# A change to a kernel

A Trainium2 kernel in Tile. Each change is traced through the code before it is run; then its result is given, and at the end why.

## The inputs

From the reference program:

~~~python
D_MODEL = 1024
BATCH = 1
SEQ = 1024
DEPTH = 1
MIX_WIDTH = D_MODEL
SSM_WIDTH = MIX_WIDTH // 2
CONV_WIDTH = MIX_WIDTH - SSM_WIDTH
SSM_GROUP = 16
SSM_N_GROUPS = SSM_WIDTH // SSM_GROUP
SSM_STATE = 64
CONV_HEAD_DIM = 64
CONV_N_HEADS = CONV_WIDTH // CONV_HEAD_DIM
CONV_K = 3
DT_MIN = 0.001
DT_MAX = 0.1
EPS = 1e-6
IN_COLS = 2 * SSM_WIDTH + 4 * CONV_WIDTH
kernel_name = "hybrid_s5_shortconv_parallel_heads"
_drawn_inputs = setup_inputs
def setup_inputs(seed: int = 0) -> dict:
    key = jax.random.key(seed)
    ks = jax.random.split(key, 20)
    f32 = jnp.float32
    x = jax.random.normal(ks[0], (BATCH, SEQ, D_MODEL), f32)
    norm_gain = 1.0 + 0.02 * jax.random.normal(ks[1], (DEPTH, D_MODEL), f32)
    w_in = jax.random.normal(ks[2], (DEPTH, D_MODEL, IN_COLS), f32) * D_MODEL ** -0.5
    n = jnp.arange(SSM_STATE, dtype=f32)
    ssm_a_re = -0.5 + 0.01 * jax.random.normal(ks[3], (DEPTH, SSM_N_GROUPS, SSM_STATE), f32)
    ssm_a_im = math.pi * n + 0.01 * jax.random.normal(ks[4], (DEPTH, SSM_N_GROUPS, SSM_STATE), f32)
    ssm_log_dt = jax.random.uniform(ks[5], (DEPTH, SSM_N_GROUPS), f32,
                                    math.log(DT_MIN), math.log(DT_MAX))
    bscale = (2.0 * SSM_GROUP) ** -0.5
    ssm_b_re = jax.random.normal(ks[6], (DEPTH, SSM_N_GROUPS, SSM_STATE, SSM_GROUP), f32) * bscale
    ssm_b_im = jax.random.normal(ks[7], (DEPTH, SSM_N_GROUPS, SSM_STATE, SSM_GROUP), f32) * bscale
    cscale = (2.0 * SSM_STATE) ** -0.5
    ssm_c_re = jax.random.normal(ks[8], (DEPTH, SSM_N_GROUPS, SSM_GROUP, SSM_STATE), f32) * cscale
    ssm_c_im = jax.random.normal(ks[9], (DEPTH, SSM_N_GROUPS, SSM_GROUP, SSM_STATE), f32) * cscale
    ssm_d = 1.0 + 0.1 * jax.random.normal(ks[10], (DEPTH, SSM_N_GROUPS, SSM_GROUP), f32)
    w_glu = jax.random.normal(ks[11], (DEPTH, SSM_WIDTH, SSM_WIDTH), f32) * SSM_WIDTH ** -0.5
    b_glu = 0.01 * jax.random.normal(ks[12], (DEPTH, SSM_WIDTH), f32)
    conv_w = jax.random.normal(ks[13], (DEPTH, CONV_K, CONV_WIDTH), f32) * CONV_K ** -0.5
    w_out = jax.random.normal(ks[14], (DEPTH, MIX_WIDTH, D_MODEL), f32) * MIX_WIDTH ** -0.5
    final_norm_gain = 1.0 + 0.02 * jax.random.normal(ks[15], (D_MODEL,), f32)
    return {"x": x, "norm_gain": norm_gain, "w_in": w_in,
            "ssm_a_re": ssm_a_re, "ssm_a_im": ssm_a_im, "ssm_log_dt": ssm_log_dt,
            "ssm_b_re": ssm_b_re, "ssm_b_im": ssm_b_im,
            "ssm_c_re": ssm_c_re, "ssm_c_im": ssm_c_im, "ssm_d": ssm_d,
            "w_glu": w_glu, "b_glu": b_glu, "conv_w": conv_w, "w_out": w_out,
            "final_norm_gain": final_norm_gain}
def setup_inputs(seed=0):
    import zlib
    import numpy as np
    out = dict(_drawn_inputs(seed))
    spreads = {}
    factors = {'norm_gain': 3.255,
     'ssm_a_re': 64.0,
     'ssm_a_im': 47.432,
     'ssm_log_dt': 48.88,
     'ssm_b_re': 64.0,
     'ssm_b_im': 64.0,
     'ssm_c_re': 64.0,
     'ssm_c_im': 64.0,
     'ssm_d': 3.412,
     'b_glu': 200.0,
     'final_norm_gain': 23.222}
    for name, (base, spread) in spreads.items():
        noise = np.random.default_rng([zlib.crc32(name.encode()), seed]).standard_normal(out[name].shape)
        drawn = base * np.exp(spread * noise) if base else spread * noise
        out[name] = __import__('jax').numpy.asarray(drawn.astype(out[name].dtype))
    for name, factor in factors.items():
        out[name] = (out[name] * factor).astype(out[name].dtype)
    return out
~~~

## The kernel

This version passes the check below.

~~~python
import itertools
import math
from contextlib import ExitStack
import concourse.bass as bass
import concourse.tile as tile
from concourse import mybir
from concourse._compat import with_exitstack
from concourse.masks import make_identity
F32 = mybir.dt.float32
F32R = mybir.dt.float32r
I32 = mybir.dt.int32
AF = mybir.ActivationFunctionType
ALU = mybir.AluOpType
MUL, ADD, SUB = ALU.mult, ALU.add, ALU.subtract
PSUM = bass.MemoryType.PSUM
DRAM = bass.MemoryType.DRAM
P = 128
D = 1024
L = 1024
T = 8
C = L // T
KT = D // P
NB = 4
G = 8
NG = 32
H = 16
S = 64
EPS = 1e-6
WARM = 34
ORDER = ("p0 0 1 m0 q0 i0 2 p1 3 4 o0 5 m1 q1 i1 6 p2 7 8 o1 z0 m2 q2 i2 9 p3 z1 10 o2 z2 m3 q3 i3 11 z3 12 13 o3 14 z4 15 "
         "z6 z5 z7")
MAGIC = 12582912.0
LOG2E = 1.4426950408889634
def _bits(v, n):
    m, e = math.frexp(v)
    return math.ldexp(round(m * (1 << n)), e - n)
def _parts(v, n, count):
    out = []
    for _ in range(count - 1):
        p = _bits(v, n)
        out.append(p)
        v -= p
    out.append(v)
    return out
@with_exitstack
def hybrid_kernel(ctx: ExitStack, tc, x, norm_gain, w_in, a_re, a_im, log_dt, b_re, b_im,
                  c_re, c_im, d_skip, w_glu, b_glu, conv_w, w_out, final_gain, out):
    nc = tc.nc
    V, A, Q, PE = nc.vector, nc.scalar, nc.gpsimd, nc.tensor
    const = ctx.enter_context(tc.tile_pool(name="const", bufs=1))
    big = ctx.enter_context(tc.tile_pool(name="big", bufs=1))
    wst = ctx.enter_context(tc.tile_pool(name="wst", bufs=2))
    dram = ctx.enter_context(tc.tile_pool(name="dram", bufs=1, space=DRAM))
    pmm = ctx.enter_context(tc.tile_pool(name="pmm", bufs=4, space=PSUM))
    psm = ctx.enter_context(tc.tile_pool(name="psm", bufs=4, space=PSUM))
    x_ci = x[0].rearrange("(c i) d -> c i d", i=T)
    out_ci = out[0].rearrange("(c i) d -> c i d", i=T)
    w_in_k = w_in[0].rearrange("(k p) n -> p k n", p=P)
    ident = const.tile([P, P], F32, name="ident")
    make_identity(nc, ident)
    sgn = const.tile([P, 1], F32, name="sgn")
    V.memset(sgn[0:S], 1.0)
    V.memset(sgn[S:P], -1.0)
    nsgn = const.tile([P, 1], F32, name="nsgn")
    V.memset(nsgn[0:S], -1.0)
    V.memset(nsgn[S:P], 1.0)
    xh = [big.tile([P, KT, 512], F32R, tag=f"xh{k}", name=f"xh{k}") for k in range(2)]
    xl = [big.tile([P, KT, 512], F32R, tag=f"xl{k}", name=f"xl{k}") for k in range(2)]
    def rsqrt_steps(parts):
        vh, y, t = (const.tile([P, 1], F32, tag=f"rs_{q}", name=f"{q}_{rsqrt_steps.n}", bufs=4) for q in ("vh", "y", "t"))
        rsqrt_steps.n += 1
        ops = [lambda: V.tensor_scalar(vh, parts[0], 0.5 / D, 0.5 * EPS, MUL, ADD)]
        for part in parts[1:]:
            ops.append(lambda part=part: V.scalar_tensor_tensor(vh, part, 0.5 / D, vh, MUL, ADD))
        ops.append(lambda: V.tensor_scalar(y.bitcast(I32), vh.bitcast(I32), -0.5, 1593268703.0, MUL, ADD))
        for _ in range(3):
            ops.append(lambda: V.scalar_tensor_tensor(t, y, vh, y, MUL, MUL))
            ops.append(lambda: V.scalar_tensor_tensor(y, t, 1.5, y, SUB, MUL, reverse0=True))
        return ops, y
    rsqrt_steps.n = 0
    def split(hi, lo, src, eng=None):
        A.copy(hi, src)
        (eng or V).tensor_tensor(lo, src, hi.bitcast(F32), SUB)
    def load_raw(c0, nm):
        wr = wst.tile([P, KT, P], F32, tag="wr", name=f"wr{nm}", bufs=2)
        nc.sync.dma_start(wr, w_in_k[:, :, c0:c0 + P])
        return wr
    def split_w(wr, nm, perm=False):
        wh = wst.tile([P, KT, P], F32R, tag="wh", name=f"wh{nm}", bufs=3)
        wl = wst.tile([P, KT, P], F32R, tag="wl", name=f"wl{nm}", bufs=3)
        if perm:
            hv, lv = (w.rearrange("p k (h g) -> p k h g", g=G) for w in (wh, wl))
            split(hv, lv, wr.rearrange("p k (g h) -> p k h g", h=H))
        else:
            split(wh, wl, wr)
        return wh, wl
    def load_w(c0, nm, perm=False):
        with tc.high_priority():
            return split_w(load_raw(c0, nm), nm, perm)
    cvp = tc.alloc_tile_pool(name="cvp", bufs=1, side="right")
    pst = tc.alloc_tile_pool(name="pstage", bufs=1, side="right")
    xw = tc.alloc_tile_pool(name="xw", bufs=1, side="right")
    par = tc.alloc_tile_pool(name="par", bufs=1)
    xpool = tc.alloc_tile_pool(name="xstage", bufs=8)
    cb = big.tile([2 * NG, 3 * S * H], F32, tag="cy", name="cb")
    cb = cb.rearrange("g (r p h) -> g r p h", h=H, r=3)
    craw = pst.tile([NG, 2, H, S], F32, name="craw")
    lam_r = pst.tile([NG, 2, 2, S], F32, name="lam_r")
    ldt = pst.tile([P, NG], F32, name="ldt")
    d_r = pst.tile([NG, H], F32, name="d_r")
    rows = pst.tile([12, P], F32, name="rows")
    rowb = pst.tile([NB, P], F32, name="rowb")
    g1r = pst.tile([KT, P], F32, name="g1r")
    g1 = const.tile([P, KT], F32, name="g1")
    x_t = [xpool.tile([P, D], F32, tag="x", name=f"x{i}") for i in range(T)]
    def halves(i):
        return (slice(0, D // 2), slice(D // 2, D)) if i < 2 else (slice(0, D),)
    def load_x(i):
        for c in halves(i):
            nc.sync.dma_start(x_t[i][:, c], x_ci[:, i, c])
    raw = []
    load_x(0)
    nc.sync.dma_start(g1r, norm_gain[0].rearrange("(k p) -> k p", p=P))
    for i in (1, "w", "w", 2, 3, 4, "w", 5, 6, 7):
        if i == "w":
            raw.append(load_raw(len(raw) * P, f"u{len(raw)}"))
        else:
            load_x(i)
    for d in range(2):
        nc.sync.dma_start(lam_r[:, 0, d, :], a_re[0])
        nc.sync.dma_start(lam_r[:, 1, d, :], a_im[0])
    nc.sync.dma_start(ldt, log_dt[0].partition_broadcast(P))
    nc.sync.dma_start(d_r, d_skip[0])
    nc.sync.dma_start(rows, conv_w[0].rearrange("k (b p) -> (k b) p", p=P))
    nc.sync.dma_start(rowb, b_glu[0].rearrange("(b p) -> b p", p=P))
    rowp = pst.tile([NB, P], F32, name="rowp")
    Q.tensor_copy(rowp.rearrange("b (h g) -> b h g", g=G), rowb.rearrange("b (g h) -> b h g", h=H))
    nc.sync.dma_start(craw[:, 0], c_re[0])
    nc.sync.dma_start(craw[:, 1], c_im[0])
    for k, src in enumerate((b_re, b_im, b_re)):
        nc.sync.dma_start(cb[NG:2 * NG, k], src[0])
        A.copy(cb[0:NG, k], craw[:, k % 2].rearrange("g h p -> g p h"))
    pw = pmm.tile([P, P], F32, tag="mm", name="ps_warm")
    for n in range(WARM):
        PE.transpose(pw, ident, ident)
    ps = pmm.tile([P, KT], F32, tag="mm", name="ps_g1")
    PE.transpose(ps, g1r, ident[0:KT, 0:KT])
    V.tensor_copy(g1, ps)
    sums = {}
    def square(i):
        ss = const.tile([P, 2], F32, tag="ss", name=f"ss{i}", bufs=4)
        sq = big.tile([P, D], F32, tag="ys2", name=f"sq{i}")
        sums[i] = []
        for k, c in enumerate(halves(i)):
            A.activation(sq[:, c], x_t[i][:, c], AF.Square, accum_out=ss[:, k:k + 1])
            sums[i].append(ss[:, k:k + 1])
    def norm(*tiles):
        todo = [rsqrt_steps(sums[i]) for i in tiles]
        for ops in itertools.zip_longest(*[ops for ops, _ in todo]):
            for op in filter(None, ops):
                op()
        for i, (_, r) in zip(tiles, todo):
            if i == 0:
                A.activation(x_t[i], x_t[i], AF.Copy, scale=r)
            else:
                cut = D // 2 if i in (1, 2) else D
                for c in range(0, D, cut):
                    V.tensor_scalar_mul(x_t[i][:, c:c + cut], x_t[i][:, c:c + cut], r)
    def turn(pair):
        pss = [psm.tile([P, 2, 2, P], F32, tag="sm", name=f"ps_x{pair}{q}") for q in range(4)]
        for j in range(2):
            for kt in range(KT):
                PE.transpose(pss[kt // 2][:, kt % 2, j], x_t[2 * pair + j][:, kt * P:(kt + 1) * P], ident)
        return pss
    def gain(pair, pss):
        n = slice(pair % 2 * 256, pair % 2 * 256 + 256)
        for kt in range(KT):
            ps = pss[kt // 2][:, kt % 2].rearrange("p a b -> p (a b)")
            if pair == 0 and kt // 2 % 2:
                V.tensor_scalar_mul(xh[0][:, kt, n], ps, g1[:, kt:kt + 1])
            else:
                A.activation(xh[pair // 2][:, kt, n], ps, AF.Copy, scale=g1[:, kt:kt + 1])
        for kt in range(KT):
            ps, hs = pss[kt // 2][:, kt % 2].rearrange("p a b -> p (a b)"), xh[pair // 2][:, kt, n]
            V.scalar_tensor_tensor(xl[pair // 2][:, kt, n], ps, g1[:, kt:kt + 1], hs.bitcast(F32), MUL, SUB)
    def product(w, half, ps, what, n=slice(0, 512), last=False):
        a, b = {"h": (w[0], xh), "l": (w[1], xh), "x": (w[0], xl)}[what]
        for kt in range(KT):
            PE.matmul(ps[:, n], a[:, kt], b[half][:, kt, n], start=what == "h" and kt == 0, stop=last and kt == KT - 1)
    def project(w, half, nm):
        ps = pmm.tile([P, 512], F32, tag="mm", name=f"mm_{nm}{half}")
        for what in "hxl":
            product(w, half, ps, what, last=what == "l")
        return ps
    uscr = dram.tile([NB, T, P, C], F32, name="uscr")
    yscr = dram.tile([NB, T, P, C], F32, name="yscr")
    zscr = dram.tile([NB, P, L], F32, name="zscr")
    def keep_u(b, half, ps):
        us = xw.tile([P, 4, C], F32, tag="us", name=f"us{b}{half}", bufs=2)
        A.copy(us, ps.rearrange("p (j c) -> p j c", c=C))
        nc.sync.dma_start(uscr[b].rearrange("j q c -> q j c")[:, 4 * half:4 * half + 4], us)
    cw = const.tile([P, 12], F32, name="cw")
    bg = const.tile([P, NB], F32, name="bg")
    lam = par.tile([P, 2, NG], F32, name="lam")
    c1 = par.tile([P, NG, H], F32, name="c1")
    c2 = par.tile([P, NG, H], F32, name="c2")
    b1 = pst.tile([P, NG, H], F32, name="b1")
    b2 = pst.tile([P, NG, H], F32, name="b2")
    dT = par.tile([H, NG], F32, name="dT")
    def transpose_params(part):
        if part == 0:
            ps = psm.tile([P, 2, NG], F32, tag="sm", name="ps_lam")
            for k in range(2):
                PE.transpose(ps[:, k], lam_r[:, k].rearrange("g d p -> g (d p)"), ident[0:NG, 0:NG])
            A.copy(lam, ps)
            ps = psm.tile([P, 16 + NG], F32, tag="sm", name="ps_rows")
            PE.transpose(ps[:, 0:12], rows, ident[0:12, 0:12])
            PE.transpose(ps[:, 12:16], rowp, ident[0:NB, 0:NB])
            PE.transpose(ps[0:H, 16:16 + NG], d_r, ident[0:NG, 0:NG])
            A.copy(cw, ps[:, 0:12])
            A.copy(bg, ps[:, 12:16])
            A.copy(dT, ps[0:H, 16:16 + NG])
            return
        off = part - 1
        for q in range(2):
            hs = slice(q * 8, q * 8 + 8)
            ps = psm.tile([P, 8, 2 * NG], F32, tag="sm", name=f"ps_cb{off}{q}")
            for h in range(8):
                PE.transpose(ps[:, h], cb[:, off:off + 2, :, 8 * q + h].rearrange("g r p -> g (r p)"), ident[0:2 * NG, 0:2 * NG])
            for dst, lo, scale in ((b2 if off else b1, NG, nsgn if off else 1.0), (c2 if off else c1, 0, -1.0 if off else sgn)):
                A.activation(dst[:, :, hs], ps[:, :, lo:lo + NG].rearrange("p h g -> p g h"), AF.Copy, scale=scale)
    uw, ups, turned = {}, {}, {}
    with tc.manual_schedule(engines={mybir.EngineType.PE, mybir.EngineType.Activation, mybir.EngineType.DVE}):
        for what in ("s0 s1 n0 n1 w0 t0 w1 g0 u00h u00l u10h u00x. s2 s3 w2 n23 u10x u10l. s4 t1 u20h u20x u20l. "
                     "g1 s5 n45 s6 s7 n67 u01h u01l u11h u11l u21h u21l t2 u01x. g2 k00 u11x. k10 u21x. k20 "
                     "u02h u02l u12h u12l u22h p0 t3 g3 u22l u02x. u12x. u22x. p1 p2 "
                     "u03h u03l u13h u13l u23h u23l u03x. k01 u13x. k11 u23x. k21").split():
            n = [int(v) for v in what[1:] if v.isdigit()]
            if what[0] == "s":
                square(n[0])
            elif what[0] == "w":
                uw[n[0]] = split_w(raw[n[0]], f"u{n[0]}", True)
            elif what[0] == "n":
                norm(*n)
            elif what[0] == "t":
                turned[n[0]] = turn(n[0])
            elif what[0] == "g":
                gain(n[0], turned[n[0]])
            elif what[0] == "p":
                transpose_params(n[0])
            elif what[0] == "u":
                b, quarter = n
                if quarter % 2 == 0 and what[3] == "h":
                    ups[b] = pmm.tile([P, 512], F32, tag="mm", name=f"mm_u{b}{quarter // 2}")
                product(uw[b], quarter // 2, ups[b], what[3], slice(quarter % 2 * 256, quarter % 2 * 256 + 256), what[-1] == ".")
            else:
                keep_u(n[0], n[1], ups[n[0]])
    xpool.release()
    w = load_w(3 * P, "u3", True)
    for half in range(2):
        keep_u(3, half, project(w, half, "u3"))
    xw.release()
    are, aim = lam[:, 0], lam[:, 1]
    sh = [P, NG]
    def small(nm):
        return par.tile(sh, F32, tag=nm, name=nm)
    def exp(dst, src, nm):
        t = [small(f"e{k}") for k in range(5)]
        xc, k0, r, p, k1 = t
        V.tensor_scalar(xc, src, -160.0, 160.0, ALU.max, ALU.min)
        V.tensor_scalar(k0, xc, LOG2E, MAGIC, MUL, ADD)
        V.tensor_scalar(k0, k0, MAGIC, None, SUB)
        hi, lo = _parts(math.log(2.0), 14, 2)
        V.scalar_tensor_tensor(r, k0, -hi, xc, MUL, ADD)
        V.scalar_tensor_tensor(r, k0, -lo, r, MUL, ADD)
        V.tensor_scalar(p, r, 1.0 / 5040.0, None, MUL)
        for n in (720.0, 120.0, 24.0, 6.0, 2.0, 1.0):
            V.scalar_tensor_tensor(p, p, 1.0 / n, r, ADD, MUL)
        V.tensor_scalar(p, p, 1.0, None, ADD)
        V.tensor_scalar(k1, k0, 0.5, MAGIC, MUL, ADD)
        V.tensor_scalar(k1, k1, MAGIC, None, SUB)
        V.tensor_tensor(k0, k0, k1, SUB)
        V.tensor_scalar(r.bitcast(I32), k1, 127.0, 8388608.0, ADD, MUL)
        V.tensor_scalar(xc.bitcast(I32), k0, 127.0, 8388608.0, ADD, MUL)
        V.tensor_tensor(p, p, r, MUL)
        V.tensor_tensor(dst, p, xc, MUL)
    def sincos(sn, cs, th):
        k0, r, r2, k1 = (small(f"e{k}") for k in range(4))
        src = th
        for period, big_ in ((2048.0 * math.pi, True), (math.pi, False)):
            V.tensor_scalar(k0, src, 1.0 / period, MAGIC, MUL, ADD)
            V.tensor_scalar(k0, k0, MAGIC, None, SUB)
            for part in _parts(period, 11, 3):
                V.scalar_tensor_tensor(r, k0, -part, src, MUL, ADD)
                src = r
        V.tensor_scalar(k1, k0, 0.5, MAGIC, MUL, ADD)
        V.tensor_scalar(k1, k1, MAGIC, None, SUB)
        V.scalar_tensor_tensor(k1, k1, -2.0, k0, MUL, ADD)
        V.tensor_tensor(k1, k1, k1, MUL)
        V.tensor_scalar(k1, k1, -2.0, 1.0, MUL, ADD)
        V.tensor_tensor(r2, r, r, MUL)
        for dst, first in ((sn, 1), (cs, 0)):
            cf = [(-1.0) ** n / math.factorial(2 * n + first) for n in range(8)]
            V.tensor_scalar(dst, r2, cf[7], None, MUL)
            for n in range(6, 0, -1):
                V.scalar_tensor_tensor(dst, dst, cf[n], r2, ADD, MUL)
            if first:
                V.scalar_tensor_tensor(dst, dst, 1.0, r, ADD, MUL)
                V.tensor_tensor(dst, dst, k1, MUL)
            else:
                V.scalar_tensor_tensor(dst, dst, 1.0, k1, ADD, MUL)
    dt, th, mag, sn, cs = (small(n) for n in ("dt", "th", "mag", "sn", "cs"))
    exp(dt, ldt, "dt")
    V.tensor_tensor(th, are, dt, MUL)
    exp(mag, th, "mag")
    V.tensor_tensor(th, aim, dt, MUL)
    sincos(sn, cs, th)
    ap = par.tile([P, 2, NG, T + 1], F32, name="ap")
    V.memset(ap[:, 0, :, 0], 1.0)
    V.memset(ap[:, 1, :, 0], 0.0)
    V.tensor_tensor(ap[:, 0, :, 1], mag, cs, MUL)
    V.tensor_tensor(ap[:, 1, :, 1], mag, sn, MUL)
    t1 = par.tile([P, NG, 4], F32, name="t1")
    for n in (1, 2, 4):
        ar, ai = (ap[:, k, :, 1:1 + n] for k in range(2))
        br, bi = (ap[:, k, :, n:n + 1].to_broadcast([P, NG, n]) for k in range(2))
        dr, di = (ap[:, k, :, 1 + n:1 + 2 * n] for k in range(2))
        tt = t1[:, :, 0:n]
        V.tensor_tensor(dr, ar, br, MUL)
        V.tensor_tensor(tt, ai, bi, MUL)
        V.tensor_tensor(dr, dr, tt, SUB)
        V.tensor_tensor(di, ar, bi, MUL)
        V.tensor_tensor(tt, ai, br, MUL)
        V.tensor_tensor(di, di, tt, ADD)
    apr = par.tile([P, 2, NG, T], F32, name="apr")
    for n in range(T):
        Q.tensor_copy(apr[:, :, :, n], ap[:, :, :, T - 1 - n])
    den, pre, qre, qim, tm = (small(n) for n in ("e0", "e1", "qre", "qim", "e2"))
    V.tensor_tensor(den, are, are, MUL)
    V.tensor_tensor(tm, aim, aim, MUL)
    V.tensor_tensor(den, den, tm, ADD)
    V.reciprocal(den, den)
    V.tensor_scalar(pre, ap[:, 0, :, 1], 1.0, None, SUB)
    pim = ap[:, 1, :, 1]
    V.tensor_tensor(qre, pre, are, MUL)
    V.tensor_tensor(tm, pim, aim, MUL)
    V.tensor_tensor(qre, qre, tm, ADD)
    V.tensor_tensor(qre, qre, den, MUL)
    V.tensor_tensor(qim, pim, are, MUL)
    V.tensor_tensor(tm, pre, aim, MUL)
    V.tensor_tensor(qim, qim, tm, SUB)
    V.tensor_tensor(qim, qim, den, MUL)
    bb = par.tile([P, NG, H], F32, name="bb")
    bs = par.tile([P, NG, H], F32, name="bs")
    tb = pst.tile([P, NG, H], F32, name="tb")
    qr_b, qi_b = (q.unsqueeze(2).to_broadcast([P, NG, H]) for q in (qre, qim))
    V.tensor_tensor(bb, b1, qr_b, MUL)
    V.tensor_tensor(tb, b2, qi_b, MUL)
    V.tensor_tensor(bb, bb, tb, ADD)
    V.tensor_tensor(bs, b2, qr_b, MUL)
    V.tensor_tensor(tb, b1, qi_b, MUL)
    V.tensor_tensor(bs, bs, tb, SUB)
    rho = small("rho")
    V.tensor_tensor(rho, mag, mag, MUL)
    V.tensor_tensor(rho, rho, rho, MUL)
    V.tensor_tensor(rho, rho, rho, MUL)
    rot = pst.tile([P, 2, 7, NG], F32, name="rot")
    for n in range(9):
        c_, s_ = (cs, sn) if n < 3 else (rot[:, 0, n - 3], rot[:, 1, n - 3])
        oc, os_ = (cs, sn) if n < 2 else (rot[:, 0, n - 2], rot[:, 1, n - 2])
        V.tensor_tensor(tm, c_, c_, MUL)
        V.tensor_tensor(den, s_, s_, MUL)
        V.tensor_tensor(pre, c_, s_, MUL)
        V.tensor_tensor(oc, tm, den, SUB)
        V.tensor_scalar(os_, pre, 2.0, None, MUL)
    rotc = par.tile([P, 7, NB, 3, G // 2], F32, name="rotc")
    for k, (src, scale) in enumerate(((0, 1.0), (1, -1.0), (1, 1.0))):
        for half in range(2):
            ps_, gs_ = slice(half * S, half * S + S), slice(half * G // 2, half * G // 2 + G // 2)
            A.activation(rotc[ps_, :, :, k], rot[ps_, src].rearrange("p n (b g) -> p n b g", g=G)[:, :, :, gs_], AF.Copy, scale=scale)
    pst.release()
    ssm = tc.alloc_tile_pool(name="ssm", bufs=1, reuse_waits="tile")
    cy = big.tile([P, NB, L], F32, tag="cy", name="cy")
    def scratch(b, nm, n):
        if b % 2:
            return ssm.tile([P, G, P], F32, tag=nm, name=f"{nm}{b}")
        return big.tile([P, G, P], F32, tag=f"ys{n}", name=f"{nm}{b}")
    toep = [ssm.tile([P, G, P], F32, name=f"tp{k}") for k in range(2)]
    for tp in toep:
        Q.memset(tp, 0.0)
    def ssm_prep(b):
        g0 = b * G
        gs = slice(g0, g0 + G)
        vv = ssm.tile([P, G, T + 1, H], F32, tag="vv", name=f"vv{b}", bufs=2)
        tv = ssm.tile([P, G, T + 1, H], F32, tag="tv", name=f"tv{b}")
        rr = ssm.tile([P, G, T, H], F32, tag="rr", name=f"rr{b}")
        tr = tv[:, :, 0:T]
        bc = [P, G, T, H]
        V.tensor_tensor(rr, bb[:, gs].unsqueeze(2).to_broadcast(bc), apr[:, 0, gs].unsqueeze(3).to_broadcast(bc), MUL)
        V.tensor_tensor(tr, bs[:, gs].unsqueeze(2).to_broadcast(bc), apr[:, 1, gs].unsqueeze(3).to_broadcast(bc), MUL)
        V.tensor_tensor(rr, rr, tr, ADD)
        bc = [P, G, T + 1, H]
        V.tensor_tensor(vv, c1[:, gs].unsqueeze(2).to_broadcast(bc), ap[:, 0, gs].unsqueeze(3).to_broadcast(bc), MUL)
        V.tensor_tensor(tv, c2[:, gs].unsqueeze(2).to_broadcast(bc), ap[:, 1, gs].unsqueeze(3).to_broadcast(bc), MUL)
        V.tensor_tensor(vv, vv, tv, ADD)
        ec = ssm.tile([P, 2, G // 2, C], F32, tag="ec", name=f"ec{b}")
        te = ssm.tile([P, 2, G // 2, C // 2], F32, tag="te", name=f"te{b}")
        V.memset(ec[:, 0, :, 0], 1.0)
        V.memset(ec[:, 1, :, 0], 0.0)
        for n in range(7):
            ln = 1 << n
            dst = ec[:, :, :, ln:2 * ln]
            for k in range(2):
                V.tensor_tensor(te[:, k, :, 0:ln], ec[:, 1 - k, :, 0:ln], rotc[:, n, b, 1 + k].unsqueeze(2).to_broadcast([P, G // 2, ln]), MUL)
            V.tensor_tensor(dst, ec[:, :, :, 0:ln], rotc[:, n, b, 0].unsqueeze(1).unsqueeze(3).to_broadcast([P, 2, G // 2, ln]), MUL)
            V.tensor_tensor(dst, dst, te[:, :, :, 0:ln], ADD)
        ee = ssm.tile([P, 2, G, C], F32, tag="ee", name=f"ee{b}")
        for half in range(2):
            for to in range(2):
                nc.sync.dma_start(ee[to * S:to * S + S, :, half * G // 2:half * G // 2 + G // 2], ec[half * S:half * S + S])
        return vv, ee, rr
    def ssm_inject(b, prep):
        vv, ee, rr = prep
        w1 = scratch(b, "w1", 3)
        for q in range(2):
            ps = psm.tile([P, 4, P], F32, tag="sm", name=f"ps_w1{b}{q}")
            for g in range(4):
                PE.transpose(ps[:, g], rr[:, 4 * q + g].rearrange("p t h -> p (t h)"), ident)
            A.copy(w1[:, 4 * q:4 * q + 4], ps)
        return w1
    def ssm_lags(b, prep):
        g0 = b * G
        gs = slice(g0, g0 + G)
        vv, ee, rr = prep
        kp = ssm.tile([H, G, T, H], F32, tag="kp", name=f"kp{b}")
        for q in range(2):
            ps = psm.tile([H, 4, P], F32, tag="sm", name=f"ps_k{b}{q}")
            for g in range(4):
                PE.matmul(ps[:, g], bb[:, g0 + 4 * q + g], vv[:, 4 * q + g, 0:T].rearrange("p t h -> p (t h)"),
                          start=True, stop=True)
            A.copy(kp[:, 4 * q:4 * q + 4], ps.rearrange("p g (t h) -> p g t h", h=H))
        dd = ssm.tile([H, G, H], F32, tag="dd", name=f"dd{b}")
        V.tensor_tensor(dd, dT[:, gs].unsqueeze(2).to_broadcast([H, G, H]),
                        ident[0:H, 0:H].unsqueeze(1).to_broadcast([H, G, H]), MUL)
        V.tensor_tensor(kp[:, :, 0], kp[:, :, 0], dd, ADD)
        tp = toep[b % 2]
        for j in range(T):
            nc.sync.dma_start(tp[H * j:H * j + H, :, H * j:P], kp.rearrange("p g t h -> p g (t h)")[:, :, 0:P - H * j])
        return tp
    def ssm_in(b, prep, w1):
        g0 = b * G
        vv, ee, rr = prep
        u2 = scratch(b, "u2", 0)
        nc.sync.dma_start(u2.rearrange("p g c -> p (g c)"), uscr[b].rearrange("j (h g) c -> (j h) (g c)", g=G))
        xa = scratch(b, "xa", 1)
        xb = scratch(b, "xb", 2)
        lo, up = slice(0, S), slice(S, P)
        for q in range(2):
            gs = slice(4 * q, 4 * q + 4)
            ps = psm.tile([P, 4, C], F32, tag="sm", name=f"ps_s{b}{q}")
            for g in range(4 * q, 4 * q + 4):
                PE.matmul(ps[:, g - 4 * q], w1[:, g], u2[:, g], start=True, stop=True)
            A.copy(xb[lo, gs], ps[up])
            A.activation(xb[up, gs], ps[lo], AF.Copy, scale=-1.0)
            V.tensor_tensor(xa[:, gs], ps, ee[:, 0, gs], MUL)
            V.tensor_tensor(xb[:, gs], xb[:, gs], ee[:, 1, gs], MUL)
            V.tensor_tensor(xa[:, gs], xa[:, gs], xb[:, gs], ADD)
            for g in range(4 * q, 4 * q + 4):
                V.tensor_tensor_scan(xa[:, g], rho[:, g0 + g:g0 + g + 1].to_broadcast([P, C]), xa[:, g], 0.0, MUL, ADD)
            A.activation(xb[lo, gs], xa[up, gs], AF.Copy, scale=-1.0)
            A.copy(xb[up, gs], xa[lo, gs])
        for q in range(2):
            gs = slice(4 * q, 4 * q + 4)
            V.tensor_tensor(xa[:, gs], xa[:, gs], ee[:, 0, gs], MUL)
            V.tensor_tensor(xb[:, gs], xb[:, gs], ee[:, 1, gs], MUL)
            V.tensor_tensor(xa[:, gs], xa[:, gs], xb[:, gs], ADD)
        return u2, xa, xb
    def ssm_out(b, prep, tp, st):
        vv = prep[0]
        u2, xa, xb = st
        for q in range(2):
            ps = psm.tile([P, 4, C], F32, tag="sm", name=f"ps_y{b}{q}")
            for k in range(4):
                g = 4 * q + k
                PE.matmul(ps[:, k], tp[:, g], u2[:, g], start=True, stop=False)
                PE.matmul(ps[:, k, 1:C], vv[:, g, 1:T + 1].rearrange("p t h -> p (t h)"), xa[:, g, 0:C - 1],
                          start=False, stop=True)
            t = xb[:, 4 * q:4 * q + 4]
            A.activation(t, ps, AF.Square)
            V.tensor_scalar(t, t, 0.044715, 1.0, MUL, ADD)
            V.tensor_tensor(t, t, ps, MUL)
            A.activation(t, t, AF.Sigmoid, scale=2.0 * math.sqrt(2.0 / math.pi))
            V.tensor_tensor(t, t, ps, MUL)
        nc.sync.dma_start(yscr[b].rearrange("i (h g) c -> (i h) (g c)", g=G), xb.rearrange("p g c -> p (g c)"))
    cv = {}
    def conv_hc(b, half):
        c0 = 2 * 512 + b * P
        if half == 0:
            vp = cvp.tile([P, T + 2, C], F32, tag="vp", name=f"vp{b}")
            cv[b] = vp, load_w(c0, f"h{b}"), load_w(c0 + 1024, f"c{b}")
        vp, w_h, w_c = cv[b]
        ph = project(w_h, half, f"h{b}")
        hs = cvp.tile([P, 512], F32, tag="ev", name=f"hs{b}{half}", bufs=3)
        A.copy(hs, ph)
        pc = project(w_c, half, f"c{b}")
        V.tensor_tensor(vp[:, 2 + 4 * half:6 + 4 * half].rearrange("p i c -> p (i c)"), hs, pc, MUL)
        if half == 0:
            return
        yb = cy[:, b]
        V.memset(vp[:, 0:2, 0], 0.0)
        V.tensor_copy(vp[:, 0:2, 1:C], vp[:, T:T + 2, 0:C - 1])
        A.activation(yb, vp[:, 0:T].rearrange("p i c -> p (i c)"), AF.Copy, scale=cw[:, b:b + 1])
        for k in (1, 2):
            V.scalar_tensor_tensor(yb, vp[:, k:k + T].rearrange("p i c -> p (i c)"), cw[:, 4 * k + b:4 * k + b + 1], yb, MUL, ADD)
    def conv_bz(b, half):
        c0 = 2 * 512 + b * P
        yb = cy[:, b]
        if half == 0:
            cv[b] = load_w(c0 + 512, f"b{b}"), load_w(c0 + 1536, f"z{b}")
        w_b, w_z = cv[b]
        n = slice(half * 512, half * 512 + 512)
        pb = project(w_b, half, f"b{b}")
        V.tensor_tensor(yb[:, n], yb[:, n], pb, MUL)
        pz = project(w_z, half, f"z{b}")
        sg = cvp.tile([P, 512], F32, tag="ev", name=f"sg{b}{half}", bufs=3)
        A.activation(sg, pz, AF.Sigmoid)
        V.tensor_tensor(sg, sg, pz, MUL)
        Q.tensor_tensor(yb[:, n], yb[:, n], sg, MUL)
    zw = {}
    def gate_z(b, half):
        if half == 0:
            zw[b] = load_w(512 + b * P, f"zs{b}", True)
        pz = project(zw[b], half, f"zs{b}")
        sg = cvp.tile([P, 512], F32, tag="ev", name=f"sgs{b}{half}", bufs=3)
        A.activation(sg, pz, AF.Sigmoid)
        V.tensor_tensor(sg, sg, pz, MUL)
        nc.sync.dma_start(zscr[b][:, half * 512:half * 512 + 512], sg)
    prep, inj, lags, st = {}, {}, {}, {}
    for what in ORDER.split():
        n = int(what.lstrip("pmiqoz"))
        if what[0] == "p":
            prep[n] = ssm_prep(n)
        elif what[0] == "m":
            inj[n] = ssm_inject(n, prep[n])
        elif what[0] == "q":
            lags[n] = ssm_lags(n, prep[n])
        elif what[0] == "i":
            with tc.high_priority():
                st[n] = ssm_in(n, prep[n], inj[n])
        elif what[0] == "o":
            ssm_out(n, prep[n], lags[n], st[n])
        elif what[0] == "z":
            gate_z(n // 2, n % 2)
        else:
            (conv_bz if n & 2 else conv_hc)(n // 4, n % 2)
    ssm.release()
    par.release()
    cvp.release()
    ph2 = tc.alloc_tile_pool(name="ph2", bufs=1, reuse_waits="tile")
    sh, sl = (ph2.tile([P, NB, L], F32R, name=f"s{k}") for k in "hl")
    wg = ph2.tile([P, 2, NB, 512], F32R, tag="wg", name="wg")
    ch, cl = (ph2.tile([P, NB, L], F32R, name=f"c{k}") for k in "hl")
    sp = tc.alloc_tile_pool(name="sp", bufs=2, reuse_waits="tile")
    def load_rows(view, k, ncol, nm):
        wr = wst.tile([P, ncol], F32, tag="wr", name=f"wr{nm}")
        nc.sync.dma_start(wr, view[k * P:k * P + P].rearrange("(g h) n -> h g n", h=H))
        return wr
    for k in range(NB):
        wr = load_rows(w_glu[0], k, 512, f"g{k}")
        hv, lv = (wg[:, m, k].rearrange("p (e h g) -> p e h g", h=H, g=G) for m in range(2))
        split(hv, lv, wr.rearrange("p (e g h) -> p e h g", h=H, g=G))
    ys = [big.tile([P, T, C], F32, tag=f"ys{b}", name=f"ys{b}") for b in range(NB)]
    for b in range(NB):
        nc.sync.dma_start(ys[b], yscr[b].rearrange("i q c -> q i c"))
        ys[b] = ys[b].rearrange("p i c -> p (i c)")
        for half in range(2):
            n = slice(half * 512, half * 512 + 512)
            split(sh[:, b, n], sl[:, b, n], ys[b][:, n], V if half else Q)
    woh, wol = [None] * 2, [None] * 2
    def load_out(part):
        woh[part] = big.tile([P, NB, D], F32R, tag="xh0" if part else "xh1", name=f"woh{part}")
        wol[part] = big.tile([P, NB, D], F32R, tag="xl0" if part else "xl1", name=f"wol{part}")
        for k in range(NB):
            if part:
                wr = wst.tile([P, D], F32, tag="wr", name=f"wro{k}")
                nc.sync.dma_start(wr, w_out[0, 512 + k * P:512 + k * P + P])
            else:
                wr = load_rows(w_out[0], k, D, f"os{k}")
            split(woh[part][:, k], wol[part][:, k], wr, V)
    for b in range(NB):
        split(ch[:, b], cl[:, b], cy[:, b], V)
    load_out(1)
    for half in range(2):
        n = slice(half * 512, half * 512 + 512)
        zt = [sp.tile([P, 512], F32, tag="zt", name=f"zt{e}{half}", bufs=4) for e in range(NB)]
        for e in range(NB):
            nc.sync.dma_start(zt[e], zscr[e][:, n])
            ps = pmm.tile([P, 512], F32, tag="mm", name=f"glu{e}{half}")
            es = slice(e * P, e * P + P)
            for m, (a, y) in enumerate(((0, sh), (1, sh), (0, sl))):
                for k in range(NB):
                    PE.matmul(ps, wg[:, a, k, es], y[:, k, n], start=m + k == 0, stop=m == 2 and k == NB - 1)
            sg = sp.tile([P, 512], F32, tag="sg", name=f"sgl{e}{half}")
            A.activation(sg, ps, AF.Sigmoid, bias=bg[:, e:e + 1])
            V.tensor_tensor(zt[e], zt[e], ys[e][:, n], MUL)
            V.tensor_tensor(ys[e][:, n], zt[e], sg, MUL)
        for e in range(NB):
            split(sh[:, e, n], sl[:, e, n], ys[e][:, n], V)
        if half == 0:
            load_out(0)
    x4 = big.tile([P, 4, D], F32, tag="cy", name="x4")
    sqs = ph2.tile([P, 3, D], F32, tag="wg", name="sqs")
    sq, g2b, xg = sqs[:, 0], sqs[:, 1], sqs[:, 2]
    nc.sync.dma_start(g2b, final_gain.partition_broadcast(P))
    for i in range(T):
        last = i == T - 1
        xr = x4[:, i % 4]
        nc.sync.dma_start(xr, x_ci[:, i, :])
        ns = slice(i * P, i * P + P)
        cuts = (0, 512, 768, D) if last else (0, 512, D)
        cols = [slice(a, b) for a, b in zip(cuts, cuts[1:])]
        pss = [pmm.tile([P, 512], F32, tag="mm", name=f"o{i}{q}") for q in range(len(cols))]
        order = [(k, q) for k in (4, 5, 6, 7, 0, 1, 2, 3) for q in range(len(cols))]
        if last:
            order.sort(key=lambda kq: kq[1])
        for k, q in order:
            yh, yl = (sh, sl) if k < NB else (ch, cl)
            wh, wl = woh[k // NB], wol[k // NB]
            k4, c = k % NB, cols[q]
            ps = pss[q][:, 0:c.stop - c.start]
            PE.matmul(ps, yh[:, k4, ns], wh[:, k4, c], start=k == 4, stop=False)
            PE.matmul(ps, yh[:, k4, ns], wl[:, k4, c], start=False, stop=False)
            PE.matmul(ps, yl[:, k4, ns], wh[:, k4, c], start=False, stop=k == 3)
        part = sp.tile([P, 4], F32, tag="ss2", name=f"ssp{i}")
        for q, c in enumerate(cols):
            V.tensor_tensor(xr[:, c], xr[:, c], pss[q][:, 0:c.stop - c.start], ADD)
            A.activation(sq[:, c], xr[:, c], AF.Square, accum_out=part[:, q:q + 1])
            if last:
                Q.tensor_tensor(xg[:, c], xr[:, c], g2b[:, c], MUL)
            if q == 0:
                steps, r = rsqrt_steps([part[:, q:q + 1] for q in range(len(cols))])
            steps.pop(0)()
        for step in steps:
            step()
        if last:
            A.activation(xr[:, 512:D], xg[:, 512:D], AF.Copy, scale=r)
            V.tensor_scalar_mul(xr[:, 0:512], xg[:, 0:512], r)
            nc.sync.dma_start(out_ci[:, i, 0:512], xr[:, 0:512])
            nc.scalar.dma_start(out_ci[:, i, 512:D], xr[:, 512:D])
        else:
            V.scalar_tensor_tensor(xr, xr, r, g2b, MUL, MUL)
            nc.sync.dma_start(out_ci[:, i, :], xr)
    sp.release()
    ph2.release()
_INS = ['x', 'norm_gain', 'w_in', 'ssm_a_re', 'ssm_a_im', 'ssm_log_dt', 'ssm_b_re', 'ssm_b_im', 'ssm_c_re', 'ssm_c_im',
        'ssm_d', 'w_glu', 'b_glu', 'conv_w', 'w_out', 'final_norm_gain']
_OUTS = [((1, 1024, 1024), 'float32')]
def kernel(**inputs):
    import numpy as _np
    import concourse.bacc as _bacc
    import concourse.tile as _tile
    from concourse import mybir as _mybir
    from concourse.bass_utils import run_bass_kernel_spmd as _run
    nc = _bacc.Bacc("TRN2", target_bir_lowering=False, num_devices=1, dynamic_dma_scratch_size=1024)
    arrays, args = {}, []
    for name in _INS:
        a = _np.ascontiguousarray(inputs[name])
        arrays[f"in_{name}_dram"] = a
        args.append(nc.dram_tensor(f"in_{name}_dram", a.shape, _mybir.dt.from_np(a.dtype), kind="ExternalInput").ap())
    for i, (shape, dtype) in enumerate(_OUTS):
        dt = _mybir.dt.from_np(_np.dtype(dtype))
        args.append(nc.dram_tensor(f"out_{i}_dram", shape, dt, kind="ExternalOutput").ap())
    with _tile.TileContext(nc) as tc:
        hybrid_kernel(tc, *args)
    r = _run(nc, [arrays], core_ids=[0])
    got = tuple(r.results[0][f"out_{i}_dram"] for i in range(len(_OUTS)))
    return got[0]
~~~

## The check

Each version is built for the chip and then run in the instruction-level simulator with its race detector on. The run must end, and the outputs must be finite and agree with the reference within bounds. A version can fail by a data race, a semaphore race, a deadlock, NaN or inf, wrong values, a read of memory that it has not written, or a refusal by the build. The simulator fills memory that was never written with NaN and refuses most reads of bytes that still belong to an earlier tile. Tile gives a tile its slot at its first write; tiles of one tag take their slots in the order in which the code first writes them, while other ready work may be reordered; a deadlock over slots is found when the kernel is built.

## Change 1, to the kernel above

~~~diff
--- before.py
+++ after.py
@@ -26,7 +26,10 @@
 H = 16
 S = 64
 EPS = 1e-6
-WARM = 34
+WARM = (26, 8, 14)
+START = ("s0 w0 c n0 s1 W0 n1 W1 w1 t0 L0 g0 L1 U010hl x0 u010x. W2 s2 s3 W3 L2 n23 u20hx u30hx L3 t1 u230l. g1 s4 x1 s5 n45 "
+         "U01231h u01lx. k00 u11lx. k10 t2 u21lx. k20 u31lx. k30 g2 s6 x2 s7 n67 U01232h u0123l u0123x. p0 t3 g3 x3 p1 p2 "
+         "U01233h u03lx. k01 u13lx. k11 u23lx. k21 u33lx. k31")
 ORDER = ("p0 0 1 m0 q0 i0 2 p1 3 4 o0 5 m1 q1 i1 6 p2 7 8 o1 z0 m2 q2 i2 9 p3 z1 10 o2 z2 m3 q3 i3 11 z3 12 13 o3 14 z4 15 "
          "z6 z5 z7")
 MAGIC = 12582912.0
@@ -85,18 +88,13 @@
         wr = wst.tile([P, KT, P], F32, tag="wr", name=f"wr{nm}", bufs=2)
         nc.sync.dma_start(wr, w_in_k[:, :, c0:c0 + P])
         return wr
-    def split_w(wr, nm, perm=False):
-        wh = wst.tile([P, KT, P], F32R, tag="wh", name=f"wh{nm}", bufs=3)
-        wl = wst.tile([P, KT, P], F32R, tag="wl", name=f"wl{nm}", bufs=3)
-        if perm:
-            hv, lv = (w.rearrange("p k (h g) -> p k h g", g=G) for w in (wh, wl))
-            split(hv, lv, wr.rearrange("p k (g h) -> p k h g", h=H))
-        else:
+    def load_w(c0, nm):
+        with tc.high_priority():
+            wr = load_raw(c0, nm)
+            wh = wst.tile([P, KT, P], F32R, tag="wh", name=f"wh{nm}", bufs=3)
+            wl = wst.tile([P, KT, P], F32R, tag="wl", name=f"wl{nm}", bufs=3)
             split(wh, wl, wr)
-        return wh, wl
-    def load_w(c0, nm, perm=False):
-        with tc.high_priority():
-            return split_w(load_raw(c0, nm), nm, perm)
+            return wh, wl
     cvp = tc.alloc_tile_pool(name="cvp", bufs=1, side="right")
     pst = tc.alloc_tile_pool(name="pstage", bufs=1, side="right")
     xw = tc.alloc_tile_pool(name="xw", bufs=1, side="right")
@@ -121,9 +119,13 @@
     raw = []
     load_x(0)
     nc.sync.dma_start(g1r, norm_gain[0].rearrange("(k p) -> k p", p=P))
-    for i in (1, "w", "w", 2, 3, 4, "w", 5, 6, 7):
+    for i in (1, "w", "w", 2, 3, "w", "w", 4, 5, 6, 7):
         if i == "w":
-            raw.append(load_raw(len(raw) * P, f"u{len(raw)}"))
+            n = len(raw)
+            wr = (wst.tile([P, KT, P], F32, tag="wr", name=f"wru{n}", bufs=2) if n < 2 else
+                  big.tile([P, KT, P], F32, tag="ys1" if n == 2 else "ys3", name=f"wru{n}"))
+            nc.sync.dma_start(wr, w_in_k[:, :, n * P:n * P + P])
+            raw.append(wr)
         else:
             load_x(i)
     for d in range(2):
@@ -133,19 +135,15 @@
     nc.sync.dma_start(d_r, d_skip[0])
     nc.sync.dma_start(rows, conv_w[0].rearrange("k (b p) -> (k b) p", p=P))
     nc.sync.dma_start(rowb, b_glu[0].rearrange("(b p) -> b p", p=P))
-    rowp = pst.tile([NB, P], F32, name="rowp")
-    Q.tensor_copy(rowp.rearrange("b (h g) -> b h g", g=G), rowb.rearrange("b (g h) -> b h g", h=H))
     nc.sync.dma_start(craw[:, 0], c_re[0])
     nc.sync.dma_start(craw[:, 1], c_im[0])
     for k, src in enumerate((b_re, b_im, b_re)):
         nc.sync.dma_start(cb[NG:2 * NG, k], src[0])
         A.copy(cb[0:NG, k], craw[:, k % 2].rearrange("g h p -> g p h"))
     pw = pmm.tile([P, P], F32, tag="mm", name="ps_warm")
-    for n in range(WARM):
-        PE.transpose(pw, ident, ident)
-    ps = pmm.tile([P, KT], F32, tag="mm", name="ps_g1")
-    PE.transpose(ps, g1r, ident[0:KT, 0:KT])
-    V.tensor_copy(g1, ps)
+    def warm(count):
+        for n in range(count):
+            PE.transpose(pw, ident, ident)
     sums = {}
     def square(i):
         ss = const.tile([P, 2], F32, tag="ss", name=f"ss{i}", bufs=4)
@@ -160,15 +158,14 @@
             for op in filter(None, ops):
                 op()
         for i, (_, r) in zip(tiles, todo):
-            if i == 0:
-                A.activation(x_t[i], x_t[i], AF.Copy, scale=r)
-            else:
-                cut = D // 2 if i in (1, 2) else D
-                for c in range(0, D, cut):
-                    V.tensor_scalar_mul(x_t[i][:, c:c + cut], x_t[i][:, c:c + cut], r)
+            cut = D // 2 if i < 4 else D
+            for c in range(0, D, cut):
+                V.tensor_scalar_mul(x_t[i][:, c:c + cut], x_t[i][:, c:c + cut], r)
     def turn(pair):
         pss = [psm.tile([P, 2, 2, P], F32, tag="sm", name=f"ps_x{pair}{q}") for q in range(4)]
         for j in range(2):
+            if pair + j == 1:
+                warm(WARM[2])
             for kt in range(KT):
                 PE.transpose(pss[kt // 2][:, kt % 2, j], x_t[2 * pair + j][:, kt * P:(kt + 1) * P], ident)
         return pss
@@ -176,16 +173,15 @@
         n = slice(pair % 2 * 256, pair % 2 * 256 + 256)
         for kt in range(KT):
             ps = pss[kt // 2][:, kt % 2].rearrange("p a b -> p (a b)")
-            if pair == 0 and kt // 2 % 2:
-                V.tensor_scalar_mul(xh[0][:, kt, n], ps, g1[:, kt:kt + 1])
-            else:
-                A.activation(xh[pair // 2][:, kt, n], ps, AF.Copy, scale=g1[:, kt:kt + 1])
+            A.activation(xh[pair // 2][:, kt, n], ps, AF.Copy, scale=g1[:, kt:kt + 1])
+    def rest(pair, pss):
+        n = slice(pair % 2 * 256, pair % 2 * 256 + 256)
         for kt in range(KT):
             ps, hs = pss[kt // 2][:, kt % 2].rearrange("p a b -> p (a b)"), xh[pair // 2][:, kt, n]
             V.scalar_tensor_tensor(xl[pair // 2][:, kt, n], ps, g1[:, kt:kt + 1], hs.bitcast(F32), MUL, SUB)
-    def product(w, half, ps, what, n=slice(0, 512), last=False):
+    def product(w, half, ps, what, n=slice(0, 512), last=False, kts=range(KT)):
         a, b = {"h": (w[0], xh), "l": (w[1], xh), "x": (w[0], xl)}[what]
-        for kt in range(KT):
+        for kt in kts:
             PE.matmul(ps[:, n], a[:, kt], b[half][:, kt, n], start=what == "h" and kt == 0, stop=last and kt == KT - 1)
     def project(w, half, nm):
         ps = pmm.tile([P, 512], F32, tag="mm", name=f"mm_{nm}{half}")
@@ -198,7 +194,7 @@
     def keep_u(b, half, ps):
         us = xw.tile([P, 4, C], F32, tag="us", name=f"us{b}{half}", bufs=2)
         A.copy(us, ps.rearrange("p (j c) -> p j c", c=C))
-        nc.sync.dma_start(uscr[b].rearrange("j q c -> q j c")[:, 4 * half:4 * half + 4], us)
+        nc.sync.dma_start(uscr[b].rearrange("j (h g) c -> g h j c", g=G)[:, :, 4 * half:4 * half + 4], us)
     cw = const.tile([P, 12], F32, name="cw")
     bg = const.tile([P, NB], F32, name="bg")
     lam = par.tile([P, 2, NG], F32, name="lam")
@@ -215,7 +211,7 @@
             A.copy(lam, ps)
             ps = psm.tile([P, 16 + NG], F32, tag="sm", name="ps_rows")
             PE.transpose(ps[:, 0:12], rows, ident[0:12, 0:12])
-            PE.transpose(ps[:, 12:16], rowp, ident[0:NB, 0:NB])
+            PE.transpose(ps[:, 12:16], rowb, ident[0:NB, 0:NB])
             PE.transpose(ps[0:H, 16:16 + NG], d_r, ident[0:NG, 0:NG])
             A.copy(cw, ps[:, 0:12])
             A.copy(bg, ps[:, 12:16])
@@ -231,34 +227,49 @@
                 A.activation(dst[:, :, hs], ps[:, :, lo:lo + NG].rearrange("p h g -> p g h"), AF.Copy, scale=scale)
     uw, ups, turned = {}, {}, {}
     with tc.manual_schedule(engines={mybir.EngineType.PE, mybir.EngineType.Activation, mybir.EngineType.DVE}):
-        for what in ("s0 s1 n0 n1 w0 t0 w1 g0 u00h u00l u10h u00x. s2 s3 w2 n23 u10x u10l. s4 t1 u20h u20x u20l. "
-                     "g1 s5 n45 s6 s7 n67 u01h u01l u11h u11l u21h u21l t2 u01x. g2 k00 u11x. k10 u21x. k20 "
-                     "u02h u02l u12h u12l u22h p0 t3 g3 u22l u02x. u12x. u22x. p1 p2 "
-                     "u03h u03l u13h u13l u23h u23l u03x. k01 u13x. k11 u23x. k21").split():
+        for what in START.split():
             n = [int(v) for v in what[1:] if v.isdigit()]
             if what[0] == "s":
                 square(n[0])
             elif what[0] == "w":
-                uw[n[0]] = split_w(raw[n[0]], f"u{n[0]}", True)
+                warm(WARM[n[0]])
+            elif what[0] == "c":
+                ps = pmm.tile([P, KT], F32, tag="mm", name="ps_g1")
+                PE.transpose(ps, g1r, ident[0:KT, 0:KT])
+                V.tensor_copy(g1, ps)
+            elif what[0] == "W":
+                pools = [(wst, "wh", 3), (wst, "wl", 3)] if n[0] < 3 else [(big, "ys0", 1), (wst, "wr", 2)]
+                uw[n[0]] = [pool.tile([P, KT, P], F32R, tag=tag, name=f"{m}u{n[0]}", bufs=bufs)
+                            for m, (pool, tag, bufs) in zip(("wh", "wl"), pools)]
+                A.copy(uw[n[0]][0], raw[n[0]])
+            elif what[0] == "L":
+                V.tensor_tensor(uw[n[0]][1], raw[n[0]], uw[n[0]][0].bitcast(F32), SUB)
             elif what[0] == "n":
                 norm(*n)
             elif what[0] == "t":
                 turned[n[0]] = turn(n[0])
             elif what[0] == "g":
                 gain(n[0], turned[n[0]])
+            elif what[0] == "x":
+                rest(n[0], turned[n[0]])
             elif what[0] == "p":
                 transpose_params(n[0])
-            elif what[0] == "u":
-                b, quarter = n
-                if quarter % 2 == 0 and what[3] == "h":
-                    ups[b] = pmm.tile([P, 512], F32, tag="mm", name=f"mm_u{b}{quarter // 2}")
-                product(uw[b], quarter // 2, ups[b], what[3], slice(quarter % 2 * 256, quarter % 2 * 256 + 256), what[-1] == ".")
+            elif what[0] in "uU":
+                blocks, quarter = n[:-1], n[-1]
+                cols = slice(quarter % 2 * 256, quarter % 2 * 256 + 256)
+                parts = what.strip("uU0123.")
+                for b in blocks:
+                    if quarter % 2 == 0 and "h" in parts:
+                        ups[b] = pmm.tile([P, 512], F32, tag="mm", name=f"mm_u{b}{quarter // 2}")
+                if what[0] == "u":
+                    todo = [(b, part, range(KT)) for b in blocks for part in parts]
+                else:
+                    todo = [(b, part, [kt]) for kt in range(KT) for b in blocks for part in parts]
+                for b, part, kts in todo:
+                    product(uw[b], quarter // 2, ups[b], part, cols, what[-1] == "." and part == parts[-1], kts)
             else:
                 keep_u(n[0], n[1], ups[n[0]])
     xpool.release()
-    w = load_w(3 * P, "u3", True)
-    for half in range(2):
-        keep_u(3, half, project(w, half, "u3"))
     xw.release()
     are, aim = lam[:, 0], lam[:, 1]
     sh = [P, NG]
@@ -529,7 +540,7 @@
     zw = {}
     def gate_z(b, half):
         if half == 0:
-            zw[b] = load_w(512 + b * P, f"zs{b}", True)
+            zw[b] = load_w(512 + b * P, f"zs{b}")
         pz = project(zw[b], half, f"zs{b}")
         sg = cvp.tile([P, 512], F32, tag="ev", name=f"sgs{b}{half}", bufs=3)
         A.activation(sg, pz, AF.Sigmoid)
@@ -561,17 +572,13 @@
     wg = ph2.tile([P, 2, NB, 512], F32R, tag="wg", name="wg")
     ch, cl = (ph2.tile([P, NB, L], F32R, name=f"c{k}") for k in "hl")
     sp = tc.alloc_tile_pool(name="sp", bufs=2, reuse_waits="tile")
-    def load_rows(view, k, ncol, nm):
-        wr = wst.tile([P, ncol], F32, tag="wr", name=f"wr{nm}")
-        nc.sync.dma_start(wr, view[k * P:k * P + P].rearrange("(g h) n -> h g n", h=H))
-        return wr
     for k in range(NB):
-        wr = load_rows(w_glu[0], k, 512, f"g{k}")
-        hv, lv = (wg[:, m, k].rearrange("p (e h g) -> p e h g", h=H, g=G) for m in range(2))
-        split(hv, lv, wr.rearrange("p (e g h) -> p e h g", h=H, g=G))
+        wr = wst.tile([P, 512], F32, tag="wr", name=f"wrg{k}")
+        nc.sync.dma_start(wr, w_glu[0, k * P:k * P + P])
+        split(wg[:, 0, k], wg[:, 1, k], wr)
     ys = [big.tile([P, T, C], F32, tag=f"ys{b}", name=f"ys{b}") for b in range(NB)]
     for b in range(NB):
-        nc.sync.dma_start(ys[b], yscr[b].rearrange("i q c -> q i c"))
+        nc.sync.dma_start(ys[b], yscr[b].rearrange("i (h g) c -> g h i c", g=G))
         ys[b] = ys[b].rearrange("p i c -> p (i c)")
         for half in range(2):
             n = slice(half * 512, half * 512 + 512)
@@ -581,11 +588,8 @@
         woh[part] = big.tile([P, NB, D], F32R, tag="xh0" if part else "xh1", name=f"woh{part}")
         wol[part] = big.tile([P, NB, D], F32R, tag="xl0" if part else "xl1", name=f"wol{part}")
         for k in range(NB):
-            if part:
-                wr = wst.tile([P, D], F32, tag="wr", name=f"wro{k}")
-                nc.sync.dma_start(wr, w_out[0, 512 + k * P:512 + k * P + P])
-            else:
-                wr = load_rows(w_out[0], k, D, f"os{k}")
+            wr = wst.tile([P, D], F32, tag="wr", name=f"wro{part}{k}")
+            nc.sync.dma_start(wr, w_out[0, 512 * part + k * P:512 * part + k * P + P])
             split(woh[part][:, k], wol[part][:, k], wr, V)
     for b in range(NB):
         split(ch[:, b], cl[:, b], cy[:, b], V)
~~~

### Trace

1. The diff, hunk by hunk.
 - `WARM` becomes a tuple and `START` replaces the inline token list.
 - `split_w` goes; `load_w` loses `perm`, tags wr/wh/wl.
 - The x loads interleave four `raw` tiles: two in tag `wr`, one in `ys1`, one in `ys3`.
 - `rowp` goes; `rowb` is transposed instead.
 - The warm transposes become `warm(count)`, still into `pw`; `ps_g1` moves to token `c`.
 - `norm` puts all scaling on V. `turn` gains `if pair + j == 1: warm(WARM[2])`.
 - `gain` is all ACT; `rest` holds the `xl` part. `product` takes `kts`.
 - `keep_u` writes `uscr` permuted.
 - The token loop gains `c`, `W`, `L`, `x`, `U`, and its `w` now calls `warm`; block 3 joins it and its later code goes.
 - `gate_z`, the `w_glu` load and `load_out` drop their permutations; the `ys` load gains one.

2. The load tiles. `wru0` and `wru1` take both `wr` slots, `wru2` takes `ys1`, `wru3` takes `ys3`. `sq` stays in `ys2`, and `whu3` takes `ys0`. Each is [P, 8, 128] of 4 bytes, 4096 B per partition, the size of `[P, G, P]` F32. Does `wlu3`, third in tag `wr`, find a slot? Its first write is `L3`. `wru0`'s readers are `A.copy(uw[n[0]][0], raw[n[0]])` at `W0` and the subtraction at `L0`, and `START` has `L0` before `L3`. The slot is free by then. `W0`, `W1`, `W2` fill the three `wh` slots; `W3` uses `ys0` and needs none.

3. The scalar tiles. `ss` has four slots. `s0 .. n0 s1 n1 s2 s3 n23 s4 s5 n45 s6 s7 n67` lets s4 reuse the slot of s0, whose reader is `n0`. The `rs_` tags likewise hold four.

4. The permutations. `us` partition p is now column p = 16g + h of the block. `"j (h g) c -> g h j c"` walks g then h, so partition 16g + h goes to scratch row 8h + g. `ssm_in` reads `uscr[b].rearrange("j (h g) c -> (j h) (g c)", g=G)`, the same row meaning. `ys` is read back by `"i (h g) c -> g h i c"` into natural order; `w_glu`, `b_glu`, the z columns and `w_out` rows are now natural too. The values agree.

5. The moved `rest`. Are `xl` columns written before an `x` product reads them? `x0` precedes `u010x.`, and it follows `g0`, which writes the `xh` it subtracts. For pair 1, `x1` precedes `u01lx.`; for pair 2, `x2` precedes `U0123l u0123l`-type work at `u0123l u0123x.`; quarter 2 is columns 0 to 255 of half 1, written by `g2`. Pair 3 has `x3` before `u03lx.`. The order holds.

6. Accumulation flags. Could quarter 1's start disturb quarter 0 in the same bank? The Trainium skill's PSUM page says `first_mm` clears the bits of the whole bank, not the data. Quarter 0 of blocks 0 and 1 ends at `u010x.`, of blocks 2 and 3 at `u230l.`; `U01231h` comes after both. In a `U` token the blocks interleave per `kt`, but each block has its own tile, so its own bank. Closed.

7. PSUM slots of pool `psm`, bufs=4. `t0` takes all four. `t1` needs them back: the readers are `g0` and `x0`, both before `t1`. `t2` follows `x1`, and `p0` with two small tiles follows `x2`. `t3` follows `p0`. No shortage.

8. PSUM slots of pool `pmm`, tag `mm`, bufs=4. The first writes, in code order:
 - `ps_warm` at `w0` (26 transposes): slot 0.
 - `ps_g1` at `c`: slot 1, read by `V.tensor_copy(g1, ps)` straight after.
 - `U010hl`: digits [0,1,0], blocks 0 and 1, quarter 0; `mm_u00` slot 2, `mm_u10` slot 3.
 - `u20hx`: `mm_u20`; slot 1 is free, since `ps_g1` has had its last read.
 - `u30hx`: `mm_u30`, the sixth tile.
 Which slot is free for the sixth? `mm_u00` is read by `k00` and `mm_u10` by `k10`, both after `g1 s4 x1 s5 n45 U01231h`. `mm_u20` has only begun. Only `ps_warm` remains.

9. When does `ps_warm` end? The question is its last `warm` call. Tokens `w0` and `w1` come early. In `turn`, `if pair + j == 1` holds for pair 0, j = 1, and also for pair 1, j = 0. So `t1` starts with `warm(14)`, which writes `pw`. `START` reads `n23 u20hx u30hx L3 t1 u230l.`: `t1` stands after `u30hx` on PE.

10. The cycle. `mm_u30`'s first matmul waits for a slot. The candidates wait for: the 14 transposes of `t1` (slot 0), or `k00`, `k10`, `k20` (slots 2, 3, 1). `k00` comes after `U01231h`, itself after `t1`. All of `t1`, `U01231h` and the stores' inputs are PE work behind `u30hx`. `tc.manual_schedule(engines={mybir.EngineType.PE, ...})` covers PE, so PE keeps the written order and `t1` cannot pass `u30hx`. The earlier code did not meet this: its `pw` had no use after the warm-up, and only three u blocks were live together.

11. Could release happen earlier? A tile's release depends on all its accessors, and the `t1` transposes access the same `pw` object. There is no fifth `pmm` slot: four banks for `pmm` and four for `psm` fill the eight of a partition. Nothing in the printed lines frees a slot.

12. The remaining tokens. `U01232h` needs `mm` slots after `k00 .. k30`, which precede it. `U01233h` reuses the tiles. These would close.

13. Weighing. Steps 2 to 7 and 12 find nothing. Steps 8 to 10 give five live `mm` tiles over four slots, with the release of the fifth's slot behind the waiter on PE. That does not depend on timing. The forecast is a deadlock over slots, found when the kernel is built.

Verdict before the run: it deadlocks (chance of passing: 7 in 100).

### Result

The version deadlocked.

~~~text
DeadlockException: Deadlock detected!
Tile mm_u30_405 (needed by I-406, InstMatmult from kernel.py::185) is waiting for a slot of tag 'mm' of pool 'pmm' (bufs=4); all of that tag's slots are held by mm_u00_291, mm_u10_292, mm_u20_388, ps_warm_154.
Tile wrc0_1252 (needed by I-1253, InstDMACopy from kernel.py::89) is waiting for a slot of tag 'wr' of pool 'wst' (bufs=2); all of that tag's slots are held by wlu3_359, wrh0_1246.
Tile whh0_1248 (needed by I-1250, InstTensorCopy from kernel.py::85) is waiting for a slot of tag 'wh' of pool 'wst' (bufs=3); all of that tag's slots are held by whu0_219, whu1_236, whu2_349.
If the tiles on a line above must be live at the same time, raise bufs= for their tag or give some of them another tag.
  line 677, in kernel: with _tile.TileContext(nc) as tc:
~~~

## Why change 1 failed

Another version passed the same check. Against the failing version:

~~~diff
--- before.py
+++ after.py
@@ -28,7 +28,7 @@
 EPS = 1e-6
 WARM = (26, 8, 14)
 START = ("s0 w0 c n0 s1 W0 n1 W1 w1 t0 L0 g0 L1 U010hl x0 u010x. W2 s2 s3 W3 L2 n23 u20hx u30hx L3 t1 u230l. g1 s4 x1 s5 n45 "
-         "U01231h u01lx. k00 u11lx. k10 t2 u21lx. k20 u31lx. k30 g2 s6 x2 s7 n67 U01232h u0123l u0123x. p0 t3 g3 x3 p1 p2 "
+         "U01231h u01lx. k00 u11lx. k10 t2 u21lx. k20 u31lx. k30 g2 s6 x2 s7 n67 U01232h u01232l u01232x. p0 t3 g3 x3 p1 p2 "
          "U01233h u03lx. k01 u13lx. k11 u23lx. k21 u33lx. k31")
 ORDER = ("p0 0 1 m0 q0 i0 2 p1 3 4 o0 5 m1 q1 i1 6 p2 7 8 o1 z0 m2 q2 i2 9 p3 z1 10 o2 z2 m3 q3 i3 11 z3 12 13 o3 14 z4 15 "
          "z6 z5 z7")
@@ -164,7 +164,7 @@
     def turn(pair):
         pss = [psm.tile([P, 2, 2, P], F32, tag="sm", name=f"ps_x{pair}{q}") for q in range(4)]
         for j in range(2):
-            if pair + j == 1:
+            if pair == 0 and j == 1:
                 warm(WARM[2])
             for kt in range(KT):
                 PE.transpose(pss[kt // 2][:, kt % 2, j], x_t[2 * pair + j][:, kt * P:(kt + 1) * P], ident)
@@ -194,7 +194,8 @@
     def keep_u(b, half, ps):
         us = xw.tile([P, 4, C], F32, tag="us", name=f"us{b}{half}", bufs=2)
         A.copy(us, ps.rearrange("p (j c) -> p j c", c=C))
-        nc.sync.dma_start(uscr[b].rearrange("j (h g) c -> g h j c", g=G)[:, :, 4 * half:4 * half + 4], us)
+        for j in range(4):
+            nc.sync.dma_start(uscr[b, 4 * half + j].rearrange("(h g) c -> g h c", g=G), us[:, j])
     cw = const.tile([P, 12], F32, name="cw")
     bg = const.tile([P, NB], F32, name="bg")
     lam = par.tile([P, 2, NG], F32, name="lam")
@@ -578,7 +579,8 @@
         split(wg[:, 0, k], wg[:, 1, k], wr)
     ys = [big.tile([P, T, C], F32, tag=f"ys{b}", name=f"ys{b}") for b in range(NB)]
     for b in range(NB):
-        nc.sync.dma_start(ys[b], yscr[b].rearrange("i (h g) c -> g h i c", g=G))
+        for i in range(T):
+            nc.sync.dma_start(ys[b][:, i], yscr[b, i].rearrange("(h g) c -> g h c", g=G))
         ys[b] = ys[b].rearrange("p i c -> p (i c)")
         for half in range(2):
             n = slice(half * 512, half * 512 + 512)
~~~

The message reports tile `mm_u30_405` waiting for a slot of tag `mm`, bufs=4, all held by `mm_u00_291`, `mm_u10_292`, `mm_u20_388` and `ps_warm_154`. The cause is `if pair + j == 1:` in `turn`. It is true for pair 0, j = 1, but also for pair 1, j = 0, so `t1` begins with `warm(WARM[2])`, 14 more transposes into `pw`.

`START` reads `u20hx u30hx L3 t1 u230l.`. PE is listed in `tc.manual_schedule`, so it keeps this order: the first matmul of `u30hx` needs a fourth u bank while `pw` still awaits its last writes in `t1`. The other three holders are read out by `k00`, `k10` and `k20`, also behind `t1`. So `mm_u30` waits on PE work queued behind it. The deciding rules come from the code and the message: a slot stays held until its tile's last access, and PE keeps the written order.

The other two waits follow. `wlu3_359` and `whu0_219`, `whu1_236`, `whu2_349` have readers among the blocked PE tokens.

The repair's `if pair == 0 and j == 1:` ends `pw` in `t0`, so `mm_u30` takes its slot. That cures the fault.

On a chip. The build stops while the instructions are being ordered, so no program exists and nothing reaches a chip.

The trace in hindsight. The forecast was right. Steps 8 to 10 decided it: they found the sixth `mm` tile, the second `warm` in `t1` and the cycle, and the message names the same four holders. Step 5 is false in "quarter 2 is columns 0 to 255 of half 1" as applied to `u0123l u0123x.`: `blocks, quarter = n[:-1], n[-1]` gives blocks 0, 1, 2 and quarter 3, columns 256 to 511, which `g3` and `x3` write later. Hence "The order holds" is false too, and step 13's "Steps 2 to 7 and 12 find nothing" inherits it. Quarter 2 also lacked its `l` and `x` products for all four blocks. This second fault was not run; the passing version has `u01232l u01232x.` instead.

To carry over. When a hand-ordered token list reuses a PSUM tile such as a warm-up target, evaluate each index condition for every token that calls it and count live tiles of the tag up to the last use. Parse each token's digits by the code's own rule.
